# A change to a kernel

A Trainium2 kernel in Tile for eight cores. Each change is traced through the code before it is run; then its result is given, and at the end why.

## The inputs

From the reference program:

~~~python
D_MODEL = 1024
BATCH = 1
SEQ = 1024
DEPTH = 1
N_MEM = 256
D_MIX = D_MODEL
POOL_WIDTH = D_MIX // 4
POOL_WINDOWS = (2, 4, 8, 16)
POOL_GROUP = POOL_WIDTH // 4
CONV_WIDTH = D_MIX // 4
CONV_KSIZE = 31
NSA_WIDTH = D_MIX - POOL_WIDTH - CONV_WIDTH
HEAD_DIM = 64
N_HEADS = NSA_WIDTH // HEAD_DIM
N_KV = 2
Q_PER_KV = N_HEADS // N_KV
KV_WIDTH = N_KV * HEAD_DIM
CMP_LEN = 32
CMP_STRIDE = 16
CMP_HIDDEN = 256
SEL_BLOCK = 64
N_SELECT = 16
WINDOW = 512
Q_BLOCK = 128
N_BRANCH = 3
N_BUCKETS = 32
MAX_EXACT = 16
MAX_DISTANCE = 128
XA_HEADS = 4
XA_HEAD_DIM = D_MODEL // XA_HEADS
D_FF = 4 * D_MODEL
EPS = 1e-6
NEG_INF = -1e30
FORCE = 1e30
IN_SPLITS = (POOL_WIDTH, 2 * CONV_WIDTH, NSA_WIDTH, 6 * KV_WIDTH, N_HEADS * N_BRANCH)
D_IN = POOL_WIDTH + 2 * CONV_WIDTH + NSA_WIDTH + 6 * KV_WIDTH + N_HEADS * N_BRANCH
kernel_name = 'hybrid_pool_conformer_nsa_decoder'
~~~

The reference program's inputs, by name, type and shape, before any split over the cores:

~~~text
x: bfloat16 [1, 1024, 1024]
mem: bfloat16 [1, 256, 1024]
rel_bias: bfloat16 [32, 8]
mix_pre_g: bfloat16 [1, 1024]
mix_post_g: bfloat16 [1, 1024]
w_in: bfloat16 [1, 1024, 2072]
pool_w: bfloat16 [1, 4, 64, 64]
pool_scale: bfloat16 [1, 256]
conv_w: bfloat16 [1, 31, 256]
conv_b: bfloat16 [1, 256]
conv_ln_g: bfloat16 [1, 256]
conv_ln_b: bfloat16 [1, 256]
conv_pw: bfloat16 [1, 256, 256]
cmp_k_pos: bfloat16 [1, 32, 64]
cmp_k_w1: bfloat16 [1, 2048, 256]
cmp_k_w2: bfloat16 [1, 256, 64]
cmp_v_pos: bfloat16 [1, 32, 64]
cmp_v_w1: bfloat16 [1, 2048, 256]
cmp_v_w2: bfloat16 [1, 256, 64]
w_out: bfloat16 [1, 1024, 1024]
xa_pre_g: bfloat16 [1, 1024]
xa_post_g: bfloat16 [1, 1024]
mem_g: bfloat16 [1, 1024]
xa_wq: bfloat16 [1, 1024, 1024]
xa_wk: bfloat16 [1, 1024, 1024]
xa_wv: bfloat16 [1, 1024, 1024]
xa_wo: bfloat16 [1, 1024, 1024]
mlp_pre_g: bfloat16 [1, 1024]
mlp_post_g: bfloat16 [1, 1024]
mlp_w1: bfloat16 [1, 1024, 4096]
mlp_w2: bfloat16 [1, 4096, 1024]
~~~

## The kernel

This version passes the check below. Parts that the changes do not touch are left out, as marked.

~~~python
# ... lines 1 to 4 stand in the diff
from concourse import bass, mybir
BF = mybir.dt.bfloat16
F32 = mybir.dt.float32
ACT = mybir.ActivationFunctionType
ALU = mybir.AluOpType
AX = mybir.AxisListType
NEG = -1e30
EPS = 1e-6
# ... lines 13 to 31 left out
def kernel(tc, ins, outs):
    nc = tc.nc
    bf16 = ml_dtypes.bfloat16
    P = 128
# ... lines 36 to 55 left out
    d_c128 = nc.inline_tensor(c128, name="kc128")
    d_c33 = nc.inline_tensor(c33, name="kc33")
    d_mtab = nc.inline_tensor(mtab.reshape(1, -1), name="kmtab")
    d_ctab = nc.inline_tensor(ctab.reshape(1, -1), name="kctab")
    d_rc = nc.inline_tensor(rc_tab, name="krc")
    d_flag = nc.inline_tensor(flag_tab, name="kflag")
    wrow = nc.dram_tensor("wrow", [8, 384], BF)
    g_ = lambda n: ins[n][0]
    x, mem, out = ins["x"][0], ins["mem"][0], outs[0][0]
    mm = nc.tensor.matmul
    tr = nc.tensor.transpose
    V, A, G, S = nc.vector, nc.scalar, nc.gpsimd, nc.sync
    with contextlib.ExitStack() as top:
        top.enter_context(tc.manual_schedule())
# ... lines 70 to 76 stand in the diff
        G_ = lambda: psG.tile([P, 1024], F32, name="G")
        Hb = psH.tile([P, 1024], BF, name="H")
        turn = [0]
        def H_():
            turn[0] ^= 1
            return Hb[:, 512 * turn[0]:512 * turn[0] + 512]
        O_ = lambda: psO.tile([P, 512], F32, name="O")
        def GB_():
            return G_()[:].bitcast(BF)
# ... lines 86 to 103 stand in the diff
            return S.dma_start(out=win_t[:, k0:k1, c0:c1], in_=w_in[:, k0:k1, c0:c1])
        load_w(1536, 2048, 0, 4)
        load_w(1536, 2048, 4, 8)
        vec = pw.tile([88, 128], BF, name="vec")
        cw = g_("conv_w")
        S.dma_start(out=vec[0:31, :], in_=cw[:, 0:128])
        S.dma_start(out=vec[31:62, :], in_=cw[:, 128:256])
        S.dma_start(out=vec[62:64, :], in_=g_("pool_scale").rearrange("(a b) -> a b", b=128))
        for i, n in enumerate(["xa_pre_g", "mem_g", "mlp_pre_g"]):
            S.dma_start(out=vec[64 + 8 * i:72 + 8 * i, :], in_=g_(n).rearrange("(a b) -> a b", b=128))
# ... lines 114 to 129 stand in the diff
        callt = ep.tile([P, 15, 16], BF, name="callt")
        mall = keep.tile([P, 8, 512], BF, name="mall")
        qpad = ep.tile([P, 8, 128], BF, name="qpad")
        kf = [ep.tile([P, 1024], BF, name=f"kf{g}") for g in range(2)]
        kw = [ep.tile([P, 640], BF, name=f"kw{g}") for g in range(2)]
        kc = [ep.tile([P, 64], BF, name=f"kc{g}") for g in range(2)]
# ... lines 136 to 141 stand in the diff
            G.tensor_tensor(r[:], r[:], nhalf[0:parts, :], op=ALU.pow)
            return r
        junk = ep.tile([P, 1024], BF, name="junk")
        ssx = ep.tile([P, 1], F32, name="ssx")
        ssh = ep.tile([32, 1], F32, name="ssh")
        A.activation(junk[:], xo[:], ACT.Square, accum_out=ssx[:])
# ... lines 148 to 186 stand in the diff
            for s, c0 in enumerate((1536, 1792)):
                mm(kv[:, 128 * s:128 * s + 128], lhsT=win_t[:, k, c0:c0 + 128], rhs=hT[:, k, 32:160], start=(k == 0 and s == 0), stop=(k == 7 and s == 1))
# ... lines 189 to 379 stand in the diff
        def pool_mix():
            dfs = []
            for b in range(2):
                s = [us[b]]
                for i in range(2 + 2 * b):
# ... lines 385 to 400 stand in the diff
            yield
        def conv_mix():
            ocv = G_()
            for b in range(2):
                for t in range(31):
                    mm(ocv[:, 128 * b:128 * b + 128], lhsT=hc[:, b, 2 + t:130 + t], rhs=diag[:, b, t, :], start=(t == 0), stop=False)
                    if t % 8 == 7:
                        yield
                mm(ocv[:, 128 * b:128 * b + 128], lhsT=onesr[:], rhs=cb[:, 128 * b:128 * b + 128], start=False, stop=True)
            st = ep.tile([P, 6], F32, name="st")
            mv = ep.tile([P, 2], F32, name="mv")
# ... lines 412 to 464 stand in the diff
                mm(om[:, 0:256], lhsT=wkv[:, 0, k, :], rhs=mT[:, k, :], start=(k == 0), stop=(k == 7))
            A.copy(ms[:, 0:256], om[:, 0:256])
            yield
            for a in range(2):
                om = G_()
                for k in range(8):
                    mm(om[:, 0:128], lhsT=mT[:, k, 128 * a:128 * a + 128], rhs=wkv[:, 1, k, :], start=(k == 0), stop=(k == 7))
                V.tensor_copy(ms[:, 256 + 128 * a:384 + 128 * a], om[:, 0:128])
# ... lines 473 to 486 stand in the diff
            r = slice(64 * g, 64 * g + 64)
            rel(kf[g][r, :].rearrange("p (a b) -> p a b", b=128), 64 * g, 64 * g + 64, 0, 0, 8)
            rel(kw[g][r, :].rearrange("p (a b) -> p a b", b=128), 64 * g, 64 * g + 64, 128, 3, 5)
            if g == 0:
                rel(vs[:], 0, 128, 256, 0, 8)
                rel(vw[:], 0, 128, 384, 3, 5)
# ... lines 493 to 501 stand in the diff
                self.lo, self.hi = (0, 1024) if br == 0 else (128, 768)
                self.n = (self.hi - self.lo) // 128
# ... lines 504 to 524 left out
            def scale(self):
                b, h = 1 + self.br, self.h
# ... lines 527 to 543 stand in the diff
                h, g = self.h, self.h // 4
                for u, vv in ((self.full, vs), (self, vw)):
                    for r in range(u.n):
                        mm(O[:, 64 * h:64 * h + 64], lhsT=u.pt[:, 128 * r:128 * r + 128], rhs=vv[:, r, 64 * g:64 * g + 64],
                           start=(u.br == 0 and r == 0), stop=(u.br == 1 and r == u.n - 1))
        class CmpUnit:
# ... lines 550 to 559 stand in the diff
                s = self.s = G_()
                for h in range(8):
                    mm(s[:, 64 * h:64 * h + 64], lhsT=qpad[:, h, :], rhs=kc[h // 4][:, :], start=(h == 0), stop=False)
# ... lines 563 to 575 stand in the diff
                V.tensor_scalar(sums[:, 0, :], sums[:, 0, :], 1e-30, None, op0=ALU.max)
                V.reciprocal(rcp[:, 0, :], sums[:, 0, :])
            def scale(self):
                G.tensor_tensor(rcp[:, 0, :], rcp[:, 0, :], gate[:, 0, :], op=ALU.mult)
                G.tensor_tensor(self.p[:], self.p[:], rcp[:, 0, :].unsqueeze(2).broadcast_to([P, 8, 64]), op=ALU.mult)
            def transposes(self):
                t = H_()
# ... lines 583 to 589 stand in the diff
                for h in range(8):
                    r = slice(64 * (h % 2), 64 * (h % 2) + 64)
                    c0 = 512 * (h % 2) + 64 * (h // 2)
# ... lines 593 to 595 left out
        def half_out(g):
            V.tensor_tensor(onat[:, 256 * g:256 * g + 256], O[:, 256 * g:256 * g + 256], ocs[:, 256 * g:256 * g + 256], op=ALU.add)
            tt = H_()
            for i in range(2):
                tr(tt[:, 128 * i:128 * i + 128], onat[:, 256 * g + 128 * i:256 * g + 128 * i + 128], I)
            V.tensor_copy(mixT[:, 4 + 2 * g:6 + 2 * g, :].rearrange("p a b -> p (a b)"), tt[:, 0:256])
# ... lines 602 to 610 stand in the diff
                at(0).score()
# ... lines 612 to 618 left out
            if at(4):
# ... lines 620 to 634 stand in the diff
        S.dma_start(out=w2s, in_=g_("mlp_w2").rearrange("(k p) n -> p k n", p=P))
# ... lines 636 to 656 left out
        def scaled_transposes(xb, gcol, dst_of):
            for hf in range(2):
                t = H_()
                for k in range(4):
                    kk = 4 * hf + k
                    tr(t[:, 128 * k:128 * k + 128], xb[:, 128 * kk:128 * kk + 128], I)
                for k in range(4):
                    kk = 4 * hf + k
                    dst, view = dst_of(kk)
                    src = view(t[:, 128 * k:128 * k + 128])
# ... lines 667 to 684 left out
        oq = G_()
# ... lines 686 to 750 left out
        def mlp(cc):
            for q in range(NQ):
                inc = cc.remote_dma_broadcast_einops(xall[q][:].rearrange("p r k t -> p r (k t)"), xT2[:, q].rearrange("p k t -> p (k t)"),
                                                     remote_sem=cc.sems[q], repeat="R p f -> S p R f")
# ... lines 755 to 762 left out
                h = lp2.tile([P, 4, 8 * TC], BF, name="hid")
# ... lines 764 to 773 left out
            def partial(q, h):
                ys = lp2.tile([P, 8, 8, TC], BF, name="ys")
                for hf in range(2):
                    o = G_()
                    for c in range(4):
                        ct = 4 * hf + c
                        for k in range(4):
                            mm(o[:, 256 * c:256 * c + 256], lhsT=w2s[:, k, 128 * ct:128 * ct + 128], rhs=h[:, k, :], start=(k == 0), stop=(k == 3))
                        if c % 2:
                            src = o[:, 256 * c - 256:256 * c + 256].rearrange("p (c r t) -> p r c t", c=2, r=8)
                            dst = ys[:, :, ct - 1:ct + 1, :]
                            if c == 3:
                                V.tensor_copy(dst, src)
                            else:
                                A.copy(dst, src)
                inc = cc.remote_dma_broadcast_einops(yin[q][:].rearrange("p r c t -> p r (c t)"), ys[:].rearrange("p r c t -> p r (c t)"),
                                                     remote_sem=cc.sems[NQ + q], rearrange="R p S f -> S p R f")
                cc.wait_inc(cc.sems[NQ + q], inc, acquire=[yin[q][:]])
            def finish(q):
# ... lines 793 to 815 left out
                inc = cc.remote_dma_broadcast_einops(oall[q], xo3[rows, :], remote_sem=cc.sems[2 * NQ + q], repeat="R p f -> S p R f")
                cc.wait_inc(cc.sems[2 * NQ + q], inc, acquire=[oall[q]])
                S.dma_start(out=out.rearrange("(r q t) n -> q t r n", r=8, q=NQ)[q], in_=oall[q])
            h0 = hidden(0)
# ... lines 820 to 830 stand in the diff
        with tc.collective(replica_groups=GRP, shared_outs=[t_[:] for t_ in xall + yin] + [oallt[:]], sems=3 * NQ) as cc2:
            mlp(cc2)
~~~

## The check

Each version is built for the chip and then run in the instruction-level simulator with its race detector on. The run must end, and the outputs must be finite and agree with the reference within bounds. A version can fail by a data race, a semaphore race, a deadlock, NaN or inf, wrong values, a read of memory that it has not written, or a refusal by the build. The simulator fills memory that was never written with NaN and refuses most reads of bytes that still belong to an earlier tile. Tile gives a tile its slot at its first write; tiles of one tag take their slots in the order in which the code first writes them, while other ready work may be reordered; a deadlock over slots is found when the kernel is built. The race detector takes semaphore waits and drains, with what follows from them, as order. Queue order serves between TensorE's matmuls and transposes, except in the row-tile case below; on another engine it does not order a compute instruction's write after an earlier compute instruction's read, whatever the distance. It also counts as data races, when nothing orders them, two engines on one PSUM bank and 32-partition quadrant, reads included; two matmuls from different row tiles of one tiling mode into one bank and quadrant; and two Pool instructions in which different Q7 cores both read or both write the same 16 partitions, the cores being counted from each operand's start partition. A wait on an engine's compute instruction covers its earlier compute instructions. Most reads of SBUF or PSUM bytes last written under another tensor's name are refused, padding included.

## Change 1, to the kernel above

~~~diff
--- before.py
+++ after.py
@@ -1,4 +1,5 @@
 import contextlib
+import itertools
 import math
 import numpy as np
 import ml_dtypes
@@ -70,7 +71,7 @@
         pid = S.partition_id()
         pidv = V.partition_id()
         keep = top.enter_context(tc.sbuf_pool(name="keep", bufs=1))
-        wbig = top.enter_context(tc.sbuf_pool(name="wbig", bufs=6))
+        wbig = top.enter_context(tc.sbuf_pool(name="wbig", bufs=2))
         psG = top.enter_context(tc.psum_pool(name="psG", bufs=3))
         psH = top.enter_context(tc.psum_pool(name="psH", bufs=1))
         psO = top.enter_context(tc.psum_pool(name="psO", bufs=1))
@@ -86,18 +87,23 @@
         early = contextlib.ExitStack()
         ep = early.enter_context(tc.sbuf_pool(name="ep", bufs=1, side="right"))
         e2 = early.enter_context(tc.sbuf_pool(name="e2", bufs=2, side="right"))
+        e3 = early.enter_context(tc.sbuf_pool(name="e3", bufs=3, side="right"))
+        e4 = early.enter_context(tc.sbuf_pool(name="e4", bufs=4, side="right"))
         pws = contextlib.ExitStack()
-        pw = pws.enter_context(tc.sbuf_pool(name="pw", bufs=1, side="right"))
+        pw = pws.enter_context(tc.sbuf_pool(name="pw", bufs=1))
+        cst = keep.tile([P, 512], BF, name="cst")
+        A.dma_start(out=cst[:], in_=d_c128[:, :])
+        I, J, M3, SW = (cst[:, 128 * i:128 * i + 128] for i in range(4))
+        gB = pw.tile([P, 1024], BF, name="gB")
+        A.dma_start(out=gB[:], in_=ins["mix_pre_g"][0:1, :].broadcast_to([P, 1024]))
+        e33 = pw.tile([33, 384 + 17 * 128], BF, name="e33")
+        A.dma_start(out=e33[:], in_=d_c33[:, :])
+        rb = ep.tile([33, 8], BF, name="rb")
         xo = keep.tile([P, 1024], BF, name="xo")
         xh = pw.tile([32, 1024], BF, name="xh")
         S.dma_start(out=xo[:], in_=x[bass.ds(pid * 128, 128), :])
         prev = S.snap((pid + 7) % 8)
         S.dma_start(out=xh[:], in_=x.rearrange("(r q) d -> r q d", q=128)[bass.ds(prev, 1), 96:128, :].rearrange("a q d -> q (a d)"))
-        vecA = pw.tile([8, 128], BF, name="vecA")
-        A.dma_start(out=vecA[:], in_=g_("mix_pre_g").rearrange("(a b) -> a b", b=128))
-        cst = keep.tile([P, 512], BF, name="cst")
-        A.dma_start(out=cst[:], in_=d_c128[:, :])
-        I, J, M3, SW = (cst[:, 128 * i:128 * i + 128] for i in range(4))
         w_in = g_("w_in").rearrange("(k p) n -> p k n", p=P)
         win_t = pw.tile([P, 8, 2072], BF, name="win_t")
         def load_w(c0, c1, k0=0, k1=8):
@@ -114,16 +120,22 @@
         CW, PSC, G_XA, G_MEM, G_MLP = 0, 62, 64, 72, 80
         flag = ep.tile([P, 1], F32, name="flag")
         S.dma_start(out=flag[:], in_=d_flag[bass.ds(pid, 1), :, :].rearrange("a p b -> p (a b)"))
-        load_w(768, 1280)
-        e33 = pw.tile([33, 384 + 17 * 128], BF, name="e33")
-        A.dma_start(out=e33[:], in_=d_c33[:, :])
-        rb = ep.tile([33, 8], BF, name="rb")
+        for g in range(2):
+            S.dma_start(out=win_t[:, :, 768:1280].rearrange("p k (j g d) -> p k j g d", g=2, d=64)[:, :, :, g, :],
+                        in_=w_in[:, :, 768 + 256 * g:1024 + 256 * g].rearrange("p k (j d) -> p k j d", d=64))
+        load_w(2048, 2072)
+        wz = keep.tile([P, 512], BF, name="wz")
+        V.memset(wz[:], 0.0)
         nhalf = keep.tile([P, 1], F32, name="nhalf")
         G.memset(nhalf[:], -0.5)
         G.memset(rb[:], NEG)
         A.dma_start(out=rb[0:32, :], in_=ins["rel_bias"][:, :])
         warm = ep.tile([P, 1], F32, name="warm")
         A.activation(warm[:], nhalf[:], ACT.Exp)
+        def spin(n):
+            t = G_()
+            for _ in range(n):
+                mm(t[:, 0:512], lhsT=wz[:, 0:128], rhs=wz[:], start=True, stop=True)
         def zero(t2d):
             G.memset(t2d.bitcast(F32), 0.0)
         kvall = ep.tile([P, 15, 512], BF, name="kvall")
@@ -136,6 +148,7 @@
         zero(kvall[:, 0:7, :].rearrange("p a b -> p (a b)"))
         zero(kf[0][:])
         zero(kf[1][:])
+        zero(qpad[:].rearrange("p a b -> p (a b)"))
         def rstd_of(ss, n, pool, name, parts=P):
             r = pool.tile([parts, 1], F32, name=name)
             G.tensor_scalar(r[:], ss, 1.0 / n, EPS, op0=ALU.mult, op1=ALU.add)
@@ -148,39 +161,30 @@
         A.activation(junk[0:32, :], xh[:], ACT.Square, accum_out=ssh[:])
         rx = rstd_of(ssx[:], 1024, ep, "rx")
         rh = rstd_of(ssh[:], 1024, ep, "rh", 32)
-        zero(callt[:, 0:7, :].rearrange("p a b -> p (a b)"))
-        zero(qpad[:].rearrange("p a b -> p (a b)"))
-        G.memset(qpad[64:65, 0:4, :], 1.0)
-        G.memset(qpad[0:1, 4:8, :], 1.0)
-        for g in range(2):
-            zero(kw[g][:])
-            zero(kc[g][:])
-        bdp = [ep.tile([P, 128], BF, name=f"bdp{b}") for b in range(2)]
-        for b in range(2):
-            zero(bdp[b][:])
-        biasc = ep.tile([P, 8, 64], BF, name="biasc")
-        zero(biasc[:].rearrange("p a b -> p (a b)"))
-        blk = ep.tile([P, 2, 16, 32], BF, name="blk")
-        zero(blk[:].rearrange("p a b c -> p (a b c)"))
-        onesr = ep.tile([1, 128], BF, name="onesr")
-        G.memset(onesr[:], 1.0)
-        gt = GB_()
-        tr(gt[:, 0:8], vecA[:, :], I[0:8, 0:8])
-        gmix = ep.tile([P, 8], F32, name="gmix")
-        V.tensor_copy(gmix[:], gt[:, 0:8])
         xn = pw.tile([P, 1024], BF, name="xn")
+        xhn = pw.tile([32, 1024], BF, name="xhn")
+        V.tensor_tensor(xn[:], xo[:], gB[:], op=ALU.mult)
+        spin(10)
+        vt = GB_()
+        tr(vt[:, 0:88], vec[:, :], I[0:88, 0:88])
+        vecT = keep.tile([P, 88], F32, name="vecT")
+        V.tensor_copy(vecT[:], vt[:, 0:88])
+        cwT = ep.tile([P, 64], BF, name="cwT")
+        V.tensor_copy(cwT[:], vt[:, 0:64])
+        spin(3)
         for i in range(2):
-            V.tensor_scalar(xn[:, 512 * i:512 * i + 512], xo[:, 512 * i:512 * i + 512], rx[:], None, op0=ALU.mult)
+            V.tensor_scalar(xn[:, 512 * i:512 * i + 512], xn[:, 512 * i:512 * i + 512], rx[:], None, op0=ALU.mult)
         hT = ep.tile([P, 8, 160], BF, name="hT")
-        tx = GB_()
-        for k in range(8):
-            tr(tx[:, 128 * k:128 * k + 128], xn[:, 128 * k:128 * k + 128], I)
-        for k in range(8):
-            src = tx[:, 128 * k:128 * k + 128]
-            if k % 3 == 2:
-                A.activation(hT[:, k, 32:160], src, ACT.Copy, scale=gmix[:, k:k + 1])
+        for i in range(2):
+            tx = GB_()
+            for k in range(4):
+                kk = 4 * i + k
+                tr(tx[:, 128 * k:128 * k + 128], xn[:, 128 * kk:128 * kk + 128], I)
+            dst, src = hT[:, 4 * i:4 * i + 4, 32:160], tx[:, 0:512].rearrange("p (k t) -> p k t", t=128)
+            if i == 0:
+                V.tensor_copy(dst, src)
             else:
-                V.tensor_scalar(hT[:, k, 32:160], src, gmix[:, k:k + 1], None, op0=ALU.mult)
+                A.copy(dst, src)
         kvs = ep.tile([P, 512], BF, name="kvs")
         kv = G_()
         for k in range(8):
@@ -189,191 +193,174 @@
             mm(kv[:, 512:768].rearrange("p (a b) -> p a b", a=2), lhsT=hT[:, k, 32:160],
                rhs=win_t[:, k, 1536:2048].rearrange("p (a b) -> p a b", a=2)[:, :, 128:256], start=(k == 0), stop=(k == 7))
         A.copy(kvs[:, 0:256], kv[:, 0:256])
-        kvs_done = V.tensor_copy(kvs[:, 256:512], kv[:, 512:768])
+        V.tensor_copy(kvs[:, 256:512], kv[:, 512:768])
         c1 = contextlib.ExitStack()
         cc = c1.enter_context(tc.collective(replica_groups=GRP, shared_outs=[kvall[:, 7:15, :], callt[:, 7:15, :], mall[:]], sems=3))
         def gather(dst, src, i):
             inc = cc.remote_dma_broadcast_einops(dst, src, remote_sem=cc.sems[i], repeat="R p f -> S p R f")
             cc.wait_inc(cc.sems[i], inc, acquire=[dst])
         gather(kvall[:, 7:15, :], kvs[:], 0)
-        def after(dma, other):
-            tc.add_manual_dep(dma.ins, other.ins.name, mybir.DependencyInfo(mybir.DependencyClass.Sync, mybir.DependencyReason.DATA), reason="queue order")
-            return dma
-        load_w(1280, 1536)
-        posr = ep.tile([32, 128], BF, name="posr")
-        cw1 = [ep.tile([P, 16, 256], BF, name=f"cw1{i}") for i in range(2)]
-        cw2 = [ep.tile([P, 2, 64], BF, name=f"cw2{i}") for i in range(2)]
-        for i, n in enumerate(("k", "v")):
-            S.dma_start(out=posr[16 * i:16 * i + 16, :], in_=g_(f"cmp_{n}_pos").rearrange("(a b) d -> a (b d)", b=2))
-        after(load_w(0, 768, 0, 4), kvs_done)
-        load_w(0, 768, 4, 8)
-        load_w(2048, 2072)
-        rc = ep.tile([P, 2, 128], F32, name="rc")
-        S.dma_start(out=rc[:].rearrange("p a b -> p (a b)"), in_=d_rc[bass.ds(pid, 1), :, :].rearrange("a p b -> p (a b)"))
-        for g, row in ((0, 64), (1, 0)):
-            S.dma_start(out=kf[g][row:row + 1, :], in_=d_mtab[:, bass.ds(pid * 128, 1024)])
-            S.dma_start(out=kw[g][row:row + 1, :], in_=d_mtab[:, bass.ds(pid * 128 + 384, 640)])
-            S.dma_start(out=kc[g][row:row + 1, :], in_=d_ctab[:, bass.ds(pid * 8, 64)])
-        for i, n in enumerate(("k", "v")):
-            S.dma_start(out=cw1[i][:], in_=g_(f"cmp_{n}_w1").rearrange("(c p) n -> p c n", p=P))
-            S.dma_start(out=cw2[i][:], in_=g_(f"cmp_{n}_w2").rearrange("(c p) n -> p c n", p=P))
-        xhn = pw.tile([32, 1024], BF, name="xhn")
-        V.tensor_scalar(xhn[:], xh[:], rh[:], flag[0:32, :], op0=ALU.mult, op1=ALU.mult)
-        th = GB_()
-        for k in range(8):
-            tr(th[:, 32 * k:32 * k + 32], xhn[:, 128 * k:128 * k + 128], I[0:32, 0:32])
-        V.tensor_tensor(hT[:, :, 0:32], th[:, 0:256].rearrange("p (k t) -> p k t", t=32), gmix[:].unsqueeze(2).broadcast_to([P, 8, 32]), op=ALU.mult)
-        tr(th[:, 512:600], vec[:, :], I[0:88, 0:88])
-        vecT = keep.tile([P, 88], F32, name="vecT")
-        V.tensor_copy(vecT[:], th[:, 512:600])
-        cwT = ep.tile([P, 64], BF, name="cwT")
-        V.tensor_copy(cwT[:], th[:, 512:576])
+        mark = ep.tile([1, 1], F32, name="mark")
+        sent = G.memset(mark[:], 0.0)
+        G.memset(qpad[64:65, 0:4, :], 1.0)
+        G.memset(qpad[0:1, 4:8, :], 1.0)
+        for g in range(2):
+            zero(kw[g][:])
+            zero(kc[g][:])
+        zero(callt[:, 0:7, :].rearrange("p a b -> p (a b)"))
+        bdp = [ep.tile([P, 128], BF, name=f"bdp{b}") for b in range(2)]
+        for b in range(2):
+            zero(bdp[b][:])
+        biasc = ep.tile([P, 8, 64], BF, name="biasc")
+        zero(biasc[:].rearrange("p a b -> p (a b)"))
+        onesr = ep.tile([1, 128], BF, name="onesr")
+        G.memset(onesr[:], 2.0)
         bw = G_()
         mm(bw[0:8, 0:384], lhsT=rb[:, :], rhs=e33[:, 0:384], start=True, stop=True)
         for j in range(17):
             mm(bw[:, 512 + 8 * j:520 + 8 * j], lhsT=e33[:, 384 + 128 * j:512 + 128 * j], rhs=rb[:, :], start=True, stop=True)
         wsb = ep.tile([8, 384], BF, name="wsb")
         V.tensor_copy(wsb[:], bw[0:8, 0:384])
-        V.tensor_copy(biasc[:, :, 47:64], bw[:, 512:648].rearrange("p (j h) -> p h j", h=8))
-        S.dma_start(out=wrow[:, :], in_=wsb[:])
+        V.tensor_tensor(xhn[:], xh[:], gB[0:32, :], op=ALU.mult)
+        V.tensor_scalar(xhn[:], xhn[:], rh[:], flag[0:32, :], op0=ALU.mult, op1=ALU.mult)
+        th = GB_()
+        for k in range(8):
+            tr(th[:, 32 * k:32 * k + 32], xhn[:, 128 * k:128 * k + 128], I[0:32, 0:32])
+        V.tensor_copy(hT[:, :, 0:32], th[:, 0:256].rearrange("p (k t) -> p k t", t=32))
+        def after(dma, other):
+            tc.add_manual_dep(dma.ins, other.ins.name, mybir.DependencyInfo(mybir.DependencyClass.Sync, mybir.DependencyReason.DATA), reason="queue order")
+            return dma
+        after(S.dma_start(out=wrow[:, :], in_=wsb[:]), sent)
+        for g, row in ((0, 64), (1, 0)):
+            S.dma_start(out=kf[g][row:row + 1, :], in_=d_mtab[:, bass.ds(pid * 128, 1024)])
+            S.dma_start(out=kw[g][row:row + 1, :], in_=d_mtab[:, bass.ds(pid * 128 + 384, 640)])
         near = ep.tile([P, 8, 256], BF, name="near")
         S.dma_start(out=near[:], in_=bass.AP(wrow[:, :].tensor, 0, [[1, 128], [384, 8], [1, 256]]))
-        diag = ep.tile([P, 2, 31, 128], BF, name="diag")
-        for b in range(2):
-            for t0, t1_ in ((0, 16), (16, 31)):
-                n = t1_ - t0
-                V.tensor_tensor(diag[:, b, t0:t1_, :], I.unsqueeze(1).broadcast_to([P, n, 128]),
-                                cwT[:, 31 * b + t0:31 * b + t1_].unsqueeze(2).broadcast_to([P, n, 128]), op=ALU.mult)
-        oq = G_()
-        for j in range(4):
-            for k in range(8):
-                for g in range(2):
-                    c0 = 768 + 256 * g + 64 * j
-                    mm(oq[64 * g:64 * g + 64, 128 * j:128 * j + 128], lhsT=win_t[:, k, c0:c0 + 64], rhs=hT[:, k, 32:160], start=(k == 0), stop=(k == 7))
-        A.mul(qpad[0:64, 0:4, :].rearrange("p a b -> p (a b)"), oq[0:64, 0:512], 0.125)
-        A.mul(qpad[64:128, 4:8, :].rearrange("p a b -> p (a b)"), oq[64:128, 0:512], 0.125)
-        okc = G_()
-        for i in range(2):
-            for k in range(8):
-                mm(okc[:, 160 * i:160 * i + 160], lhsT=win_t[:, k, 1280 + 128 * i:1408 + 128 * i], rhs=hT[:, k, :], start=(k == 0), stop=(k == 7))
-        okc3 = okc[:, 0:320].rearrange("p (i t) -> p i t", i=2)
-        kcT = ep.tile([P, 2, 160], BF, name="kcT")
-        kp = ep.tile([P, 2, 2, 160], BF, name="kp")
-        A.copy(kcT[:], okc3)
-        V.tensor_copy(kp[0:64, :, 0, :], okc3[0:64])
-        V.tensor_copy(kp[64:128, :, 1, 0:159], okc3[64:128, :, 1:160])
-        mm(okc[:, 512:832], lhsT=SW, rhs=kcT[:].rearrange("p i t -> p (i t)"), start=True, stop=True)
-        okw3 = okc[:, 512:832].rearrange("p (i t) -> p i t", i=2)
-        A.copy(kp[0:64, :, 1, :], okw3[0:64])
-        V.tensor_copy(kp[64:128, :, 0, 0:159], okw3[64:128, :, 1:160])
-        tp = H_()
-        tr(tp[:, 0:32], posr[:, :], I[0:32, 0:32])
-        posT = ep.tile([P, 32], BF, name="posT")
-        V.tensor_copy(posT[:], tp[:, 0:32])
-        for i in range(2):
-            for c8 in range(2):
-                o_ = 16 + 16 * c8
-                for g in range(2):
-                    src = kp[:, i, g, o_:o_ + 128].rearrange("p (b c h) -> p c b h", c=8, h=2)[:, :, :, 0]
-                    G.tensor_tensor(blk[:, i, 8 * c8:8 * c8 + 8, 8 * g:8 * g + 8], src,
-                                    posT[:, 16 * i + 8 * c8:16 * i + 8 * c8 + 8].unsqueeze(2).broadcast_to([P, 8, 8]), op=ALU.add)
-        mixT = keep.tile([P, 8, 128], BF, name="mixT")
-        hc = ep.tile([P, 2, 160], BF, name="hc")
-        us = []
-        pu = G_()
-        for b in range(2):
-            for k in range(8):
-                mm(pu[:, 160 * b:160 * b + 160], lhsT=win_t[:, k, 128 * b:128 * b + 128], rhs=hT[:, k, :], start=(k == 0), stop=(k == 7))
-        for b in range(2):
-            u = ep.tile([P, 160], F32, name=f"u{b}")
-            V.tensor_copy(u[:], pu[:, 160 * b:160 * b + 160])
-            us.append(u)
-        pa = G_()
-        for b in range(2):
-            for hf, c0 in enumerate((256 + 128 * b, 512 + 128 * b)):
-                for k in range(8):
-                    mm(pa[:, 512 * b + 160 * hf:512 * b + 160 * hf + 160], lhsT=win_t[:, k, c0:c0 + 128], rhs=hT[:, k, :], start=(k == 0), stop=(k == 7))
-            tg = e2.tile([P, 160], F32, name="tg")
-            A.activation(tg[:], pa[:, 512 * b + 160:512 * b + 320], ACT.Tanh, scale=0.5)
-            V.tensor_scalar(tg[:], tg[:], 0.5, 0.5, op0=ALU.mult, op1=ALU.add)
-            V.tensor_tensor(hc[:, b, :], pa[:, 512 * b:512 * b + 160], tg[:], op=ALU.mult)
-        og = H_().bitcast(F32)
-        for k in range(8):
-            mm(og[:, 0:24], lhsT=hT[:, k, 32:160], rhs=win_t[:, k, 2048:2072], start=(k == 0), stop=(k == 7))
-        gate = ep.tile([P, 3, 8], F32, name="gate")
-        A.activation(gate[:], og[:, 0:24].rearrange("p (h b) -> p b h", b=3), ACT.Tanh, scale=0.5)
-        V.tensor_scalar(gate[:], gate[:], 0.5, 0.5, op0=ALU.mult, op1=ALU.add)
-        pws.close()
-        at_ = early.enter_context(tc.sbuf_pool(name="at", bufs=1, side="right", reuse_waits="tile"))
-        at2 = early.enter_context(tc.sbuf_pool(name="at2", bufs=2, side="right", reuse_waits="tile"))
-        e4 = early.enter_context(tc.sbuf_pool(name="e4", bufs=4, side="right", reuse_waits="tile"))
-        cb = ep.tile([1, 256], BF, name="cb")
-        S.dma_start(out=cb[:], in_=ins["conv_b"][:, :])
-        lng = ep.tile([P, 256], BF, name="lng")
-        lnb = ep.tile([P, 256], BF, name="lnb")
-        S.dma_start(out=lng[:], in_=ins["conv_ln_g"][0:1, :].broadcast_to([P, 256]))
-        S.dma_start(out=lnb[:], in_=ins["conv_ln_b"][0:1, :].broadcast_to([P, 256]))
-        pwt = ep.tile([P, 2, 256], BF, name="pwt")
-        S.dma_start(out=pwt[:], in_=g_("conv_pw").rearrange("(k p) n -> p k n", p=P))
+        load_w(1280, 1536)
+        posr = ep.tile([32, 128], BF, name="posr")
+        cw1 = [ep.tile([P, 16, 256], BF, name=f"cw1{i}") for i in range(2)]
+        cw2 = [ep.tile([P, 2, 64], BF, name=f"cw2{i}") for i in range(2)]
+        load_w(0, 768, 0, 4)
+        load_w(0, 768, 4, 8)
+        for i, n in enumerate(("k", "v")):
+            S.dma_start(out=posr[16 * i:16 * i + 16, :], in_=g_(f"cmp_{n}_pos").rearrange("(a b) d -> a (b d)", b=2))
+        rc = ep.tile([P, 2, 128], F32, name="rc")
+        S.dma_start(out=rc[:].rearrange("p a b -> p (a b)"), in_=d_rc[bass.ds(pid, 1), :, :].rearrange("a p b -> p (a b)"))
         pw_ = g_("pool_w")
         for b in range(2):
             S.dma_start(out=bdp[b][0:64, 0:64], in_=pw_[2 * b])
             S.dma_start(out=bdp[b][64:128, 64:128], in_=pw_[2 * b + 1])
-        memt = at_.tile([P, 2, 1024], BF, name="memt")
-        S.dma_start(out=memt[:], in_=mem.rearrange("(a p) d -> p a d", p=P))
-        wkv = at_.tile([P, 2, 8, 128], BF, name="wkv")
-        S.dma_start(out=wkv[:, 0], in_=g_("xa_wk").rearrange("(k p) n -> p k n", p=P))
-        S.dma_start(out=wkv[:, 1], in_=g_("xa_wv").rearrange("(k p) n -> p k n", p=P))
-        def wload(pool, ap):
-            t = pool.tile([P, 4096], BF, name="w")
-            v = t[:].rearrange("p (k n) -> p k n", k=ap.shape[1])
-            S.dma_start(out=v, in_=ap)
-            return v
-        def wload2(n):
-            v = g_(n).rearrange("(k p) n -> p k n", p=P)
-            return [wload(wbig, v[:, 4 * i:4 * i + 4, :]) for i in range(2)]
-        wout = wload2("w_out")
-        gpost = []
-        def load_post(n):
-            t = keep.tile([P, 1024], BF, name=n)
-            S.dma_start(out=t[:], in_=ins[n][0:1, :].broadcast_to([P, 1024]))
-            gpost.append(t)
-        load_post("mix_post_g")
-        wq = wload2("xa_wq")
-        wo = wload2("xa_wo")
-        load_post("xa_post_g")
-        load_post("mlp_post_g")
+        cb = ep.tile([1, 256], BF, name="cb")
+        S.dma_start(out=cb[:], in_=ins["conv_b"][:, :])
+        for i, n in enumerate(("k", "v")):
+            S.dma_start(out=cw1[i][:], in_=g_(f"cmp_{n}_w1").rearrange("(c p) n -> p c n", p=P))
+            S.dma_start(out=cw2[i][:], in_=g_(f"cmp_{n}_w2").rearrange("(c p) n -> p c n", p=P))
+        for g, row in ((0, 64), (1, 0)):
+            S.dma_start(out=kc[g][row:row + 1, :], in_=d_ctab[:, bass.ds(pid * 8, 64)])
+        diag = ep.tile([P, 2, 31, 128], BF, name="diag")
+        def tap(eng, i):
+            b, t = divmod(i, 31)
+            if eng is A:
+                A.activation(diag[:, b, t, :], I, ACT.Copy, scale=vecT[:, i:i + 1])
+            else:
+                eng.tensor_scalar(diag[:, b, t, :], I, vecT[:, i:i + 1], None, op0=ALU.mult)
+        oq = G_()
+        for j in range(4):
+            for k in range(8):
+                mm(oq[:, 128 * j:128 * j + 128], lhsT=win_t[:, k, 768 + 128 * j:896 + 128 * j], rhs=hT[:, k, 32:160], start=(k == 0), stop=(k == 7))
+        for k in range(8):
+            mm(oq[:, 512:536], lhsT=hT[:, k, 32:160], rhs=win_t[:, k, 2048:2072], start=(k == 0), stop=(k == 7))
+        A.mul(qpad[0:64, 0:4, :].rearrange("p a b -> p (a b)"), oq[0:64, 0:512], 0.125)
+        V.tensor_scalar(qpad[64:128, 4:8, :].rearrange("p a b -> p (a b)"), oq[64:128, 0:512], 0.125, None, op0=ALU.mult)
+        gate = ep.tile([P, 3, 8], F32, name="gate")
+        A.activation(gate[:], oq[:, 512:536].rearrange("p (h b) -> p b h", b=3), ACT.Tanh, scale=0.5)
+        V.tensor_scalar(gate[:], gate[:], 0.5, 0.5, op0=ALU.mult, op1=ALU.add)
+        V.tensor_copy(biasc[:, :, 47:64], bw[:, 512:648].rearrange("p (j h) -> p h j", h=8))
+        for i in range(0, 12):
+            tap(A, i)
+        for i in range(12, 22):
+            tap(G, i)
+        for i in range(22, 34):
+            tap(V, i)
+        mixT = keep.tile([P, 8, 128], BF, name="mixT")
+        hc = ep.tile([P, 2, 160], BF, name="hc")
         cs = ep.tile([P, 16], BF, name="cs")
+        blk = ep.tile([P, 2, 16, 16], BF, name="blk")
+        us = [ep.tile([P, 160], F32, name=f"u{b}") for b in range(2)]
+        def compress_keys():
+            okc = G_()
+            for i in range(2):
+                for k in range(8):
+                    mm(okc[:, 160 * i:160 * i + 160], lhsT=win_t[:, k, 1280 + 128 * i:1408 + 128 * i], rhs=hT[:, k, :], start=(k == 0), stop=(k == 7))
+                if i == 0:
+                    yield
+            okc3 = okc[:, 0:320].rearrange("p (i t) -> p i t", i=2)
+            kcT = ep.tile([P, 2, 160], BF, name="kcT")
+            kp = ep.tile([P, 2, 2, 160], BF, name="kp")
+            A.copy(kcT[:], okc3)
+            V.tensor_copy(kp[0:64, :, 0, :], okc3[0:64])
+            V.tensor_copy(kp[64:128, :, 1, 0:159], okc3[64:128, :, 1:160])
+            yield
+            mm(okc[:, 512:832], lhsT=SW, rhs=kcT[:].rearrange("p i t -> p (i t)"), start=True, stop=True)
+            okw3 = okc[:, 512:832].rearrange("p (i t) -> p i t", i=2)
+            A.copy(kp[0:64, :, 1, :], okw3[0:64])
+            V.tensor_copy(kp[64:128, :, 0, 0:159], okw3[64:128, :, 1:160])
+            yield
+            tp = GB_()
+            tr(tp[:, 0:32], posr[:, :], I[0:32, 0:32])
+            posT = ep.tile([P, 32], BF, name="posT")
+            V.tensor_copy(posT[:], tp[:, 0:32])
+            for i in range(2):
+                for c8 in range(2):
+                    o_ = 16 + 16 * c8
+                    for g in range(2):
+                        src = kp[:, i, g, o_:o_ + 128].rearrange("p (b c h) -> p c b h", c=8, h=2)[:, :, :, 0]
+                        V.tensor_tensor(blk[:, i, 8 * c8:8 * c8 + 8, 8 * g:8 * g + 8], src,
+                                        posT[:, 16 * i + 8 * c8:16 * i + 8 * c8 + 8].unsqueeze(2).broadcast_to([P, 8, 8]), op=ALU.add)
+            yield
+        def projections():
+            pu = G_()
+            for b in range(2):
+                for k in range(8):
+                    mm(pu[:, 160 * b:160 * b + 160], lhsT=win_t[:, k, 128 * b:128 * b + 128], rhs=hT[:, k, :], start=(k == 0), stop=(k == 7))
+                A.copy(us[b][:], pu[:, 160 * b:160 * b + 160])
+                yield
+            for b in range(2):
+                pa = G_()
+                for hf, c0 in enumerate((256 + 128 * b, 512 + 128 * b)):
+                    for k in range(8):
+                        mm(pa[:, 160 * hf:160 * hf + 160], lhsT=win_t[:, k, c0:c0 + 128], rhs=hT[:, k, :], start=(k == 0), stop=(k == 7))
+                    if hf == 0:
+                        yield
+                tg = e2.tile([P, 160], F32, name="tg")
+                A.activation(tg[:], pa[:, 160:320], ACT.Tanh, scale=0.5)
+                V.scalar_tensor_tensor(hc[:, b, :], tg[:], 1.0, pa[:, 0:160], op0=ALU.add, op1=ALU.mult)
+                yield
         def compress():
             oh = G_()
             for i in range(2):
-                for c in range(16):
-                    mm(oh[32 * i:32 * i + 32, 0:256], lhsT=blk[:, i, c, :], rhs=cw1[i][:, c, :], start=(c == 0), stop=(c == 15))
-                    if c % 4 == 3:
-                        yield
-            z = oh[0:64, 0:256]
-            z2 = ep.tile([64, 256], F32, name="z2")
-            zc = ep.tile([64, 256], F32, name="zc")
-            V.tensor_copy(zc[:], z)
-            yield
-            V.tensor_tensor(z2[:], zc[:], zc[:], op=ALU.mult)
+                for hh in range(2):
+                    c0 = 32 * i + 16 * hh
+                    for c in range(16):
+                        mm(oh[:, c0:c0 + 16], lhsT=cw1[i][:, c, 128 * hh:128 * hh + 128], rhs=blk[:, i, c, :], start=(c == 0), stop=(c == 15))
+                    yield
+            z = ep.tile([P, 64], F32, name="z")
+            z2 = ep.tile([P, 64], F32, name="z2")
+            V.tensor_copy(z[:], oh[:, 0:64])
+            V.tensor_tensor(z2[:], z[:], z[:], op=ALU.mult)
             V.tensor_scalar(z2[:], z2[:], 0.044715, 1.0, op0=ALU.mult, op1=ALU.add)
-            V.tensor_tensor(z2[:], z2[:], zc[:], op=ALU.mult)
+            V.tensor_tensor(z2[:], z2[:], z[:], op=ALU.mult)
             A.activation(z2[:], z2[:], ACT.Tanh, scale=math.sqrt(2 / math.pi))
             yield
-            hid = ep.tile([64, 256], BF, name="hid")
-            V.scalar_tensor_tensor(hid[:], z2[:], 1.0, zc[:], op0=ALU.add, op1=ALU.mult)
-            t = H_()
-            for hh in range(2):
-                tr(t[:, 64 * hh:64 * hh + 64], hid[:, 128 * hh:128 * hh + 128], I[0:64, 0:64])
-            hidT = ep.tile([P, 2, 64], BF, name="hidT")
-            V.tensor_copy(hidT[:].rearrange("p a b -> p (a b)"), t[:, 0:128])
-            yield
-            o = H_().bitcast(F32)
+            hid = ep.tile([P, 64], BF, name="hid")
+            V.scalar_tensor_tensor(hid[:], z2[:], 1.0, z[:], op0=ALU.add, op1=ALU.mult)
+            yield
+            o = G_()
             for i in range(2):
                 for g in range(2):
                     for hh in range(2):
-                        mm(o[64 * g:64 * g + 64, 8 * i:8 * i + 8], lhsT=cw2[i][:, hh, :], rhs=hidT[:, hh, 32 * i + 8 * g:32 * i + 8 * g + 8], start=(hh == 0), stop=(hh == 1))
+                        c0 = 32 * i + 16 * hh + 8 * g
+                        mm(o[64 * g:64 * g + 64, 8 * i:8 * i + 8], lhsT=cw2[i][:, hh, :], rhs=hid[:, c0:c0 + 8], start=(hh == 0), stop=(hh == 1))
             A.mul(cs[:], o[:, 0:16], 0.5)
             gather(callt[:, 7:15, :], cs[:], 1)
             yield
@@ -385,16 +372,16 @@
                     d = 1 << i
                     n = e2.tile([P, 160], F32, name=f"s{i}")
                     lo = (2 << i) - 1
-                    G.tensor_tensor(n[:, lo:160], s[-1][:, lo:160], s[-1][:, lo - d:160 - d], op=ALU.add)
+                    V.tensor_tensor(n[:, lo:160], s[-1][:, lo:160], s[-1][:, lo - d:160 - d], op=ALU.add)
                     s.append(n)
                 mean = e2.tile([P, 128], F32, name="mean")
-                G.tensor_tensor(mean[0:64, :], s[-2][0:64, 32:160], rc[0:64, b, :], op=ALU.mult)
-                G.tensor_tensor(mean[64:128, :], s[-1][64:128, 32:160], rc[64:128, b, :], op=ALU.mult)
+                V.tensor_tensor(mean[0:64, :], s[-2][0:64, 32:160], rc[0:64, b, :], op=ALU.mult)
+                V.tensor_tensor(mean[64:128, :], s[-1][64:128, 32:160], rc[64:128, b, :], op=ALU.mult)
                 df = e2.tile([P, 128], BF, name="df")
-                G.tensor_tensor(df[:], mean[:], us[b][:, 32:160], op=ALU.subtract)
+                V.tensor_tensor(df[:], mean[:], us[b][:, 32:160], op=ALU.subtract)
                 dfs.append(df)
-            yield
-            op_ = H_().bitcast(F32)
+                yield
+            op_ = G_()
             for b in range(2):
                 mm(op_[:, 128 * b:128 * b + 128], lhsT=bdp[b][:], rhs=dfs[b][:], start=True, stop=True)
                 A.activation(mixT[:, b, :], op_[:, 128 * b:128 * b + 128], ACT.Copy, scale=vecT[:, PSC + b:PSC + b + 1])
@@ -412,53 +399,62 @@
             V.bn_stats(st[:], ocv[:, 0:256])
             V.bn_aggr(mv[:], st[:])
             rl = ep.tile([P, 1], F32, name="rl")
-            G.tensor_scalar(rl[:], mv[:, 1:2], EPS, None, op0=ALU.add)
+            G.tensor_scalar(rl[:], mv[:, 1:2], 4.0 * EPS, None, op0=ALU.add)
             G.tensor_tensor(rl[:], rl[:], nhalf[:], op=ALU.pow)
             yield
             cv = ep.tile([P, 256], F32, name="cv")
             V.tensor_scalar(cv[:], ocv[:, 0:256], mv[:, 0:1], rl[:], op0=ALU.subtract, op1=ALU.mult)
-            G.tensor_tensor(cv[:], cv[:], lng[:], op=ALU.mult)
-            G.tensor_tensor(cv[:], cv[:], lnb[:], op=ALU.add)
-            yield
+            V.tensor_tensor(cv[:], cv[:], lng[:], op=ALU.mult)
+            V.tensor_tensor(cv[:], cv[:], lnb[:], op=ALU.add)
             th2 = ep.tile([P, 256], F32, name="th2")
             A.activation(th2[:], cv[:], ACT.Tanh, scale=0.5)
+            yield
             sl = ep.tile([P, 256], BF, name="sl")
             V.scalar_tensor_tensor(sl[:], th2[:], 1.0, cv[:], op0=ALU.add, op1=ALU.mult)
             yield
-            tsl = H_()
+            tsl = GB_()
             for b in range(2):
                 tr(tsl[:, 128 * b:128 * b + 128], sl[:, 128 * b:128 * b + 128], I)
             slT = ep.tile([P, 256], BF, name="slT")
             V.tensor_copy(slT[:], tsl[:, 0:256])
             yield
-            opw = H_().bitcast(F32)
+            opw = G_()
             for b in range(2):
                 for k in range(2):
                     mm(opw[:, 128 * b:128 * b + 128], lhsT=pwt[:, k, 128 * b:128 * b + 128], rhs=slT[:, 128 * k:128 * k + 128], start=(k == 0), stop=(k == 1))
             A.mul(mixT[:, 2:4, :].rearrange("p a b -> p (a b)"), opw[:, 0:256], 0.5)
             yield
-        mT = at_.tile([P, 8, 256], BF, name="mT")
-        mjunk = at_.tile([P, 1024], BF, name="mjunk")
-        ms = at_.tile([P, 512], BF, name="ms")
+        mT = ep.tile([P, 8, 256], BF, name="mT")
+        ms = ep.tile([P, 512], BF, name="ms")
+        memt = ep.tile([P, 2, 1024], BF, name="memt")
+        wkv = ep.tile([P, 2, 8, 128], BF, name="wkv")
+        lng = ep.tile([P, 256], BF, name="lng")
+        lnb = ep.tile([P, 256], BF, name="lnb")
+        S.dma_start(out=lng[:], in_=ins["conv_ln_g"][0:1, :].broadcast_to([P, 256]))
+        S.dma_start(out=lnb[:], in_=ins["conv_ln_b"][0:1, :].broadcast_to([P, 256]))
+        pwt = ep.tile([P, 2, 256], BF, name="pwt")
+        S.dma_start(out=pwt[:], in_=g_("conv_pw").rearrange("(k p) n -> p k n", p=P))
+        S.dma_start(out=memt[:], in_=mem.rearrange("(a p) d -> p a d", p=P))
+        S.dma_start(out=wkv[:, 0], in_=g_("xa_wk").rearrange("(k p) n -> p k n", p=P))
+        S.dma_start(out=wkv[:, 1], in_=g_("xa_wv").rearrange("(k p) n -> p k n", p=P))
         def memkv():
-            for k in range(8):
-                G.tensor_scalar(wkv[:, :, k, :], wkv[:, :, k, :], vecT[:, G_MEM + k:G_MEM + k + 1], None, op0=ALU.mult)
             rms = []
             for a in range(2):
                 ssm = e2.tile([P, 1], F32, name="ssm")
-                A.activation(mjunk[:], memt[:, a, :], ACT.Square, accum_out=ssm[:])
+                A.activation(junk[:], memt[:, a, :], ACT.Square, accum_out=ssm[:])
                 rms.append(rstd_of(ssm[:], 1024, e2, "rm"))
                 yield
             for a in range(2):
-                mn = at2.tile([P, 1024], BF, name="mn")
-                V.tensor_scalar(mn[:], memt[:, a, :], rms[a][:], None, op0=ALU.mult)
+                mn = memt[:, a, :]
+                V.tensor_scalar(mn, mn, rms[a][:], None, op0=ALU.mult)
                 for hf in range(2):
                     yield
-                    t = H_()
+                    t = GB_()
                     for k in range(4):
                         kk = 4 * hf + k
                         tr(t[:, 128 * k:128 * k + 128], mn[:, 128 * kk:128 * kk + 128], I)
-                    V.tensor_copy(mT[:, 4 * hf:4 * hf + 4, 128 * a:128 * a + 128], t[:].rearrange("p (k t) -> p k t", k=4))
+                    V.tensor_tensor(mT[:, 4 * hf:4 * hf + 4, 128 * a:128 * a + 128], t[:, 0:512].rearrange("p (k t) -> p k t", k=4),
+                                    vecT[:, G_MEM + 4 * hf:G_MEM + 4 * hf + 4].unsqueeze(2).broadcast_to([P, 4, 128]), op=ALU.mult)
             yield
             om = G_()
             for k in range(8):
@@ -473,14 +469,26 @@
                 yield
             gather(mall[:], ms[:], 2)
             yield
+        def wload(pool, ap):
+            t = pool.tile([P, 4096], BF, name="w")
+            v = t[:].rearrange("p (k n) -> p k n", k=ap.shape[1])
+            S.dma_start(out=v, in_=ap)
+            return v
+        def wload2(n, pool=wbig):
+            v = g_(n).rearrange("(k p) n -> p k n", p=P)
+            return [wload(pool, v[:, 4 * i:4 * i + 4, :]) for i in range(2)]
+        wout = wload2("w_out")
+        gpost = []
+        def load_post(n):
+            t = keep.tile([P, 1024], BF, name=n)
+            S.dma_start(out=t[:], in_=ins[n][0:1, :].broadcast_to([P, 1024]))
+            gpost.append(t)
+        load_post("mix_post_g")
         def drain(g):
             for _ in g:
                 pass
-        drain(pool_mix())
-        drain(compress())
-        drain(conv_mix())
-        vs = at_.tile([P, 8, 128], BF, name="vs")
-        vw = at_.tile([P, 5, 128], BF, name="vw")
+        vs = ep.tile([P, 8, 128], BF, name="vs")
+        vw = ep.tile([P, 5, 128], BF, name="vw")
         def rel(dst, p0, p1, c0, first, n):
             V.tensor_copy(dst, kvall[p0:p1, bass.ds(pidv + first, n), c0:c0 + 128])
         for g in range(2):
@@ -493,9 +501,9 @@
         negm = ep.tile([P, 3, 8], F32, name="negm")
         sums = ep.tile([P, 3, 8], F32, name="sums")
         rcp = ep.tile([P, 3, 8], F32, name="rcp")
-        onat = at_.tile([P, 512], BF, name="onat")
+        onat = ep.tile([P, 512], BF, name="onat")
         O = O_()
-        ocs = at_.tile([P, 512], F32, name="ocs")
+        ocs = ep.tile([P, 512], F32, name="ocs")
         class Unit:
             def __init__(self, h, br):
                 self.h, self.br = h, br
@@ -527,17 +535,12 @@
                 p = self.p[:, 0:128 * self.n]
                 G.tensor_scalar(p, p, rcp[:, b, h:h + 1], gate[:, b, h:h + 1], op0=ALU.mult, op1=ALU.mult)
             def transposes(self):
-                self.pt = e4.tile([P, 1024], BF, name="pt")
-                for r0 in range(0, self.n, 4):
-                    t = H_()
-                    r1 = min(self.n, r0 + 4)
-                    for r in range(r0, r1):
-                        tr(t[:, 128 * (r - r0):128 * (r - r0) + 128], self.p[:, 128 * r:128 * r + 128], I)
-                    dst = self.pt[:, 128 * r0:128 * r1]
-                    if (self.br == 0 and r0 == 4) or (self.br == 1 and r0 == 0 and self.h % 2):
-                        A.copy(dst, t[:, 0:128 * (r1 - r0)])
-                    else:
-                        V.tensor_copy(dst, t[:, 0:128 * (r1 - r0)])
+                self.pt = e3.tile([P, 1024], BF, name="pt")
+                for r in range(self.n):
+                    tr(Hb[:, 128 * r:128 * r + 128], self.p[:, 128 * r:128 * r + 128], I)
+                c = 512 if self.br == 0 else 256
+                V.tensor_copy(self.pt[:, 0:c], Hb[:, 0:c])
+                A.copy(self.pt[:, c:128 * self.n], Hb[:, c:128 * self.n])
             def pv(self):
                 if self.br == 0:
                     return
@@ -550,10 +553,10 @@
             def score(self):
                 for g in range(2):
                     V.tensor_copy(kc[g][64 * g:64 * g + 64, :].rearrange("p (a b) -> p a b", b=8), callt[64 * g:64 * g + 64, bass.ds(pidv, 8), 0:8])
-                vcr = at_.tile([P, 64], BF, name="vcr")
+                vcr = ep.tile([P, 64], BF, name="vcr")
                 V.tensor_copy(vcr[:].rearrange("p (a b) -> p a b", b=8), callt[:, bass.ds(pidv, 8), 8:16])
                 t = H_()
-                self.vc = at_.tile([P, 128], BF, name="vc")
+                self.vc = ep.tile([P, 128], BF, name="vc")
                 for hf in range(2):
                     tr(t[64 * hf:64 * hf + 64, 0:128], vcr[:], I)
                 V.tensor_copy(self.vc[:], t[:, 0:128])
@@ -563,13 +566,13 @@
                 mm(s[:, 0:512], lhsT=I, rhs=biasc[:].rearrange("p h j -> p (h j)"), start=False, stop=True)
             def rowmax(self):
                 s3 = self.s[:, 0:512].rearrange("p (h j) -> p h j", j=64)
-                m = at_.tile([P, 8], F32, name="mc")
+                m = ep.tile([P, 8], F32, name="mc")
                 V.tensor_reduce(m[:], s3, axis=AX.X, op=ALU.max)
                 V.tensor_scalar(m[:], m[:], -1e20, None, op0=ALU.max)
-                self.sc = at_.tile([P, 8, 64], F32, name="sc")
+                self.sc = ep.tile([P, 8, 64], F32, name="sc")
                 V.tensor_tensor(self.sc[:], s3, m[:].unsqueeze(2).broadcast_to([P, 8, 64]), op=ALU.subtract)
             def exp(self):
-                self.p = at_.tile([P, 8, 64], BF, name="pc")
+                self.p = ep.tile([P, 8, 64], BF, name="pc")
                 A.activation(self.p[:], self.sc[:], ACT.Exp)
             def recip(self):
                 V.tensor_reduce(sums[:, 0, :], self.p[:], axis=AX.X, op=ALU.add)
@@ -583,7 +586,7 @@
                 p2 = self.p[:].rearrange("p h j -> p (h j)")
                 for i in range(4):
                     tr(t[:, 128 * i:128 * i + 128], p2[:, 128 * i:128 * i + 128], I)
-                self.pt = at_.tile([P, 512], BF, name="pct")
+                self.pt = ep.tile([P, 512], BF, name="pct")
                 V.tensor_copy(self.pt[:], t[:])
             def pv(self):
                 o = G_()
@@ -602,9 +605,9 @@
         units = [Unit(h, br) for h in range(8) for br in range(2)]
         for f, w in zip(units[0::2], units[1::2]):
             w.full = f
-        units.insert(4, CmpUnit())
+        units.append(CmpUnit())
         NU = len(units)
-        filler = memkv()
+        filler = itertools.chain(compress_keys(), projections(), pool_mix(), conv_mix(), compress(), memkv())
         for i in range(NU + 5):
             at = lambda d: units[i - d] if 0 <= i - d < NU else None
             if at(0):
@@ -620,15 +623,25 @@
                 at(4).transposes()
             if at(5):
                 at(5).pv()
-            if i - 5 == 8:
-                half_out(0)
-            next(filler, None)
+            taps = {0: (34, 40), 1: (40, 46), 2: (46, 52), 3: (52, 57), 4: (57, 62)}.get(i, (0, 0))
+            for j in range(*taps):
+                tap(A if j % 2 else V, j)
+            for _ in range(3 if i < 14 else 1):
+                next(filler, None)
+            if i == 6:
+                pws.close()
+                wp = top.enter_context(tc.sbuf_pool(name="wp", bufs=4, reuse_waits="tile"))
+                wq = wload2("xa_wq", wp)
+                load_post("xa_post_g")
+                wo = wload2("xa_wo", wp)
         drain(filler)
+        half_out(0)
         half_out(1)
         c1.close()
         early.close()
         lp = top.enter_context(tc.sbuf_pool(name="lp", bufs=1, side="right", reuse_waits="tile"))
         lp2 = top.enter_context(tc.sbuf_pool(name="lp2", bufs=2, side="right", reuse_waits="tile"))
+        load_post("mlp_post_g")
         w1s = wload(lp, g_("mlp_w1").rearrange("(k p) n -> p k n", p=P))
         w2t = lp.tile([P, 4096], BF, name="w2")
         w2s = w2t[:].rearrange("p (k n) -> p k n", k=4)
@@ -820,11 +833,11 @@
             h1 = hidden(1)
             partial(0, h0)
             h2 = hidden(2)
+            partial(1, h1)
             finish(0)
-            partial(1, h1)
             h3 = hidden(3)
+            partial(2, h2)
             finish(1)
-            partial(2, h2)
             partial(3, h3)
             finish(2)
             finish(3)
~~~

### Trace

**1. Hunks.**
- Imports: `itertools`.
- `wbig` 6 to 2 slots; new `e3`; `e4` is opened earlier; `pw` moves to the left side.
- `gB` replaces `vecA`/`gmix`; `e33`, `rb`, `cst` move up.
- q columns of `win_t` are loaded permuted; `wz` and `spin` are new; `qpad` is zeroed earlier.
- `hT` is filled by two four-block copies; `vecT` comes from `vt`.
- `mark`/`sent` order the `wrow` store; `onesr` becomes 2.0.
- `diag` is built by `tap` on A, G, V; gate and q share `oq`.
- Key compression, projections, pool, conv, compress and memory work become generators feeding the attention loop.
- Most `at_` tiles go to `ep`; `pt` goes to `e3`; `CmpUnit` moves last.
- `pws.close()` moves inside the loop, where `wp` is new; `partial` moves before `finish`.

**2. Normalisation.** Is `hT` still complete? `xn = xo*gB`, then times `rx`; `i=0` fills k 0..3 by V and `i=1` k 4..7 by A, columns 32:160. Columns 0:32 come from `xhn = xh*gB[0:32]*rh*flag`. The gain is per column before the transpose instead of per partition after, so the product agrees. `vec` rows are 31+31+2+24=88, all loaded before `vt`. `spin` reads only `wz`, which V memsets, and writes a G tile that nobody reads.

**3. q permutation.** `win_t` column 768+128j+64g+d receives `w_in` column 768+256g+64j+d. For j=0, `lhsT=win_t[:,k,768:896]` gives head 0 on partitions 0..63 and head 4 on 64..127; j=3 gives heads 3 and 7. This matches `qpad[0:64,0:4]` and `qpad[64:128,4:8]`. A and V read the same bank on different quadrants, which the Trainium skill's PSUM page permits. The gate occupies columns 512:536, the second bank. The mask rows `qpad[64:65,0:4]` and `qpad[0:1,4:8]` are set after the zero and lie outside the q writes. The DMA has p, k, j, d as dimensions with a contiguous last run.

**4. Conv scaling.** `hc` is now (tanh+1)·a, twice the old value. The bias row is doubled by `onesr` 2.0 and epsilon becomes `4.0 * EPS`, so (2x−2m)/sqrt(4v+4e) equals the old result. The `scalar_tensor_tensor` has one SBUF and one PSUM input, which is legal.

**5. Compress.** `oh[:, c0:c0+16]` has c0 = 0, 16, 32, 48 and holds hidden units on partitions. Each group ends before the next `start`, so cleared written-bits hurt nobody. `hid[:, c0:c0+8]` with c0 = 32i+16hh+8g feeds `o[64g:64g+64, 8i:8i+8]`, contracting over 128 partitions, as before. `blk` has 16 columns, both halves written. `kp` column 159 of the shifted halves is unwritten; the even picks from 32 reach 158 at most. Closed.

**6. Generator order.** Is anything read before it is traced? Yields: `compress_keys` 4, `projections` 6, `pool_mix` 3, `conv_mix` 6+5=11, `compress` 7. The last use of `win_t` is within call 10, at i=3; `pws.close()` comes at i=6 after 21 calls. Conv starts at call 14, at i=4. Taps precede the fillers of their iteration: 34 exist before the loop, 62 by i=4, while b=1 conv starts at call 17, at i=5. The second gather is issued in call 31, at i=10. `CmpUnit` is unit 16 and scores at i=16, so `callt` has been gathered. `mall` is drained before `c1.close()`.

**7. PSUM slots.** Can the three G slots lock? Lines 612 to 618 are left out; `transposes` stands under `at(4)`, and the named stages rowmax, exp, recip and scale lie between. If exp is the stage at distance 1, then at `score` i the live tiles are s_i, s_{i−1} and one open filler (`okc`, `pu`, `pa`, `ocv` or `oh`): three. exp then frees s_{i−1} before the fillers run. No generator opens a second G tile while an earlier one still has uses ahead: `tp` follows the last read of `okc`, `tsl` that of `ocv`, `o` that of `oh`. Before the loop, `bw`, `th` and `oq` are three, and `th` is read out first. On that offset no fourth tile appears, but the offset rests on unprinted lines.

**8. `pt` in three slots.** Full unit 2m writes `pt` at i=2m+4, its window unit at 2m+5, and unit 2m+2 at 2m+6, before `pv` of the window unit frees the pair. That is three live, exactly `bufs=3`. `Hb` holds 8×128 bf16; V copies 0:c and A the rest. One tensor, one bank: Tile serialises the two engines.

**9. `O` and `CmpUnit`.** Each head's group in `O` starts after the former head's stop. `ocs` is written only by `CmpUnit.pv` at i=21; `half_out(0)` and `half_out(1)` now follow the loop, so neither reads it unwritten.

**10. Engine rules.** The Pool taps start at partition 0 in every operand, so the cores match. The pool-mix operations moved to V have both inputs at 0 or both at 64: no quadrant split. `mT` takes one PSUM input and `vecT`; the memory gain moves from `wkv` to the rows, which is equivalent. `mn` in place is elementwise on identical addresses.

**11. Waits.** `kvs_done` vanishes with its only user, the `after` on `load_w`. `after(..., sent)` makes the `wrow` store wait for a Pool memset that follows gather 0; that memset and the Pool work before it need no DMA issued at or behind that store, so there is no cycle. Semaphores 0, 1, 2 are each used once, with the same amounts.

**12. Space.** Printed `ep` tiles, padded to 32 bytes: 107456. `e2` 8064, `e3` 6144; `e4` is used only in unprinted lines, and four 2048-byte slots would make 8192. Left: `keep` 20864, `wbig` 16384, `pw` 46720. Together 213824 against about 208 KiB, if every pool is charged its final size at once. The sum charges all of `keep`, yet `xa_post_g` is first written after `pw` closes and `mlp_post_g` after `early` closes; without those 4096 bytes it is 209728. Late `ep` tiles such as `onat`, `ocs` and `sc` weigh similarly. How pools are charged, and the size of `e4`, are not printed, so this stays open and no fault is established.

**13. MLP order.** hidden 2 reuses h0's slot after `partial(0)`, and hidden 3 h1's after `partial(1)`. `ys` of partial 2 reuses that of partial 0. Each `q` keeps its own semaphores on all cores. No cycle.

**14. Weighing.** No race, wrong index or early read was found. The one material doubt is the tight space sum, a build refusal if pools are charged whole. The riskiest new access is `CmpUnit.score` reading `callt` late, closed by `range(3 if i < 14 else 1)`, which issues the gather at i=10. The forecast is a pass.

Verdict before the run: it passes the check (chance of passing: 66 in 100).

### Result

The version was refused by the build.

~~~text
ValueError: Not enough space for pool "pw" with 45.625 kb per partition, max_allocated=0 in MemoryType.SB. There was 44.65625 kb per partition left
Pool allocated at kernel.py:93
~~~

## Trying a fix

Step 12 found it: pools are charged whole. `pw` asks for 45.625 KiB, its 46720 bytes, and 44.65625 KiB is left, so 992 bytes are missing. A repair must free that much; `xhn` costs 2048 bytes although `xh` can be scaled in place.

~~~diff
--- before.py
+++ after.py
@@ -163,5 +163,5 @@
         rh = rstd_of(ssh[:], 1024, ep, "rh", 32)
         xn = pw.tile([P, 1024], BF, name="xn")
-        xhn = pw.tile([32, 1024], BF, name="xhn")
+        xhn = xh
         V.tensor_tensor(xn[:], xo[:], gB[:], op=ALU.mult)
         spin(10)
~~~

`pw` falls to 44672 bytes against 45728 left, a margin of 1056. The raw `xh` is read only by its Square activation, traced before the in-place product, and Tile makes that write wait for it; both Vector operations then use identical addresses. `wp` needs 32768 bytes once `pw` closes. What remains is a fault behind the refusal: a PSUM slot deadlock in the loop, or a shortage in a later pool. Neither seems likely. Chance of passing: 77 in 100.

The patched version was refused by the build.

~~~text
ValueError: Unable to balance aps with more than 3 dims for APs win_t_142 and w_in with shapes [128, 8, 4, 64] and [128, 8, 4, 64]; aps [[16576, 128], [2072, 8], [128, 4], [1, 64]] and [[2072, 128], [265216, 8], [64, 4], [1, 64]]
Generated at kernel.py:124
ant_traceback:   File "test.py", line 546, in test_kernel
_ret = kernel(tc, ins, outs)
File "kernel.py", line 124, in kernel
S.dma_start(out=win_t[:, :, 768:1280].rearrange("p k (j g d) -> p k j g d", g=2, d=64)[:, :, :, g, :],
I-154:  SP DMACopy wait:S[DMAHW7_88]>=16 out=[sym_ap(win_t_142)] in=[sym_ap(w_in)] queue=qSPDynamicHW mode=Copy oob_is_err=True cce_op=AluOpType.bypass single_packet=False ant_dge_precooked=False  update:S[DMAHW7_88]+=16 layer=timed_kernel
~~~

### A second try, on top of the first

The first fault is gone: no pool is refused, and a fault it hid now shows. The build cannot balance a DMA with more than three dimensions, at line 124, the permuted query load into `win_t`. For one `g` its shape is [128, 8, 4, 64]. In `win_t` the steps are 16576, 2072, 128, 1: head pairs lie 128 columns apart with runs of 64, so j and d do not merge. In `w_in` step 64 with count 64 would merge, but the other side forbids it. Step 3 counted p, k, j, d and let them pass; the change brought in this `rearrange`. A repair must leave three dimensions on both sides. One DMA per `j` gives p, k, d with the same columns; one per `k` would need twice as many. The other printed loads have at most three.

~~~diff
--- before.py
+++ after.py
@@ -122,6 +122,7 @@
         S.dma_start(out=flag[:], in_=d_flag[bass.ds(pid, 1), :, :].rearrange("a p b -> p (a b)"))
         for g in range(2):
-            S.dma_start(out=win_t[:, :, 768:1280].rearrange("p k (j g d) -> p k j g d", g=2, d=64)[:, :, :, g, :],
-                        in_=w_in[:, :, 768 + 256 * g:1024 + 256 * g].rearrange("p k (j d) -> p k j d", d=64))
+            for j in range(4):
+                S.dma_start(out=win_t[:, :, 768 + 128 * j + 64 * g:832 + 128 * j + 64 * g],
+                            in_=w_in[:, :, 768 + 256 * g + 64 * j:832 + 256 * g + 64 * j])
         load_w(2048, 2072)
         wz = keep.tile([P, 512], BF, name="wz")
~~~

Each of the eight DMAs now has shape [128, 8, 64] on both sides, and together they fill columns 768 to 1279 once, each 64-column block from the same source as before. Every DMA has 1024 runs over its engines, far under the descriptor limit. The query matmuls wait for more writers, which Tile tracks. The main risk is another hidden fault later in the build, such as PSUM slots in the loop, or a race in the run. Chance of passing: 74 in 100.

The patched version passed the check.

The run confirms both patches together; neither was run alone with the other fault absent, and the patched version was not run on a chip. They cure both refusals and keep all parts of the change. The first try said that step 12 found the fault; step 12 only raised it as a doubt, left the charging of pools open and established no fault. What is given up is small: the first product on `xh` now waits for its Square activation, and the permuted load takes eight DMAs instead of two. No other printed load needs the same mending.

## Why change 1 failed

Two faults stood in the build, the second hidden by the first.

The first is of space. An open pool takes the sum of its tags times `bufs` for its whole life, however late a tile is written; this is inferred from the refusal together with the printed sizes. Before the change, `memt`, `wkv`, `mT`, `ocs`, `sc` and others stood in `at_`, opened only after `pws.close()`, so they could reuse the room of `pw`. The change puts them in `ep`, open beside it; the moved tiles come to 24224 bytes. Aliasing `xhn` to `xh` frees 2048 of the bytes in `pw`, more than the shortage.

The second is of shape. The build must describe each side of a DMA with at most three dimensions, after merging what merges; the second refusal names the limit of 3. Before the change `load_w(768, 1280)` kept the plain order, with p, k and one contiguous run, and the query matmuls picked their 64 columns themselves.

On a chip. The build refuses this version, so no program exists and nothing reaches a chip.

The trace in hindsight. Step 12 went wrong. Its sum, 213824 against about 208 KiB, was already about 1,000 over. It was then excused: "without those 4096 bytes it is 209728". That assumed a pool is charged only for tiles written so far, which would have left about 3,100 bytes free, and `pw` did not fit.

The code pointed the same way. The passing kernel opens `at_` only after `pws.close()`, an arrangement with little purpose if late tiles cost nothing early. The full sum falls 160 bytes below what the message implies if the limit is 212992; the printed text does not settle where those lie.

Step 3 went wrong too. It counted the dimensions p, k, j, d of the permuted load and took "a contiguous last run" as enough, without asking whether j and d merge on both sides. The second run refused exactly this load, and the patched version, with one copy per j and g, passed.

Step 14 called the space sum "the one material doubt", yet forecast a pass. There were two faults.

To carry over. When a change moves tiles from a pool opened after another closes into one open beside it, add each open pool at its full size, tags times `bufs`, and do not subtract tiles that are written late. When it permutes a load, count the dimensions left after merging on both sides: more than three are refused.
